# A change to a kernel

A Trainium2 kernel in raw Bass. Each change is traced through the code before it is run; then its result is given, and at the end why.

## The inputs

From the reference program:

~~~python
D_MODEL = 1024
BATCH = 1
SEQ = 256
DEPTH = 4
N_MIXERS = 3
SB_HEADS = 16
SB_HEAD_DIM = D_MODEL // SB_HEADS
SB_BLOCK = 128
SSD_EXPAND = 2
SSD_D_INNER = SSD_EXPAND * D_MODEL
SSD_HEAD_DIM = 64
SSD_HEADS = SSD_D_INNER // SSD_HEAD_DIM
SSD_GROUPS = 8
SSD_HPG = SSD_HEADS // SSD_GROUPS
SSD_STATE = 128
SSD_CONV = 4
SSD_CHUNK = 128
SSD_CONV_DIM = SSD_D_INNER + 2 * SSD_GROUPS * SSD_STATE
SSD_IN_DIM = SSD_D_INNER + SSD_CONV_DIM + SSD_HEADS
SSD_NORM_GROUP = SSD_D_INNER // SSD_GROUPS
SC_WIDTH = 3
D_FF = 2816
RMS_EPS = 1e-6
N_SB_LAYERS = (DEPTH + 2) // 3
N_SSD_LAYERS = (DEPTH + 1) // 3
N_SC_LAYERS = DEPTH // 3
kernel_name = "hybrid_sb_ssd_shortconv_macaron"
_drawn_inputs = setup_inputs
def setup_inputs(seed: int = 0) -> dict:
    key = jax.random.key(seed)
    ks = jax.random.split(key, 24)
    f32 = jnp.float32
    def wn(k, shape, fan_in):
        return jax.random.normal(k, shape, f32) * (fan_in ** -0.5)
    def gain(k, shape):
        return 1.0 + 0.01 * jax.random.normal(k, shape, f32)
    dt0 = jnp.exp(jax.random.uniform(ks[14], (N_SSD_LAYERS, SSD_HEADS), f32)
                  * (np.log(0.1) - np.log(0.001)) + np.log(0.001))
    dt_bias = dt0 + jnp.log(-jnp.expm1(-dt0))
    return {
        "x": jax.random.normal(ks[0], (BATCH, SEQ, D_MODEL), f32),
        "ffn1_norm": gain(ks[1], (DEPTH, D_MODEL)),
        "ffn1_w_gu": wn(ks[2], (DEPTH, D_MODEL, 2 * D_FF), D_MODEL),
        "ffn1_w_down": wn(ks[3], (DEPTH, D_FF, D_MODEL), D_FF),
        "mix_norm": gain(ks[4], (DEPTH, D_MODEL)),
        "ffn2_norm": gain(ks[5], (DEPTH, D_MODEL)),
        "ffn2_w_gu": wn(ks[6], (DEPTH, D_MODEL, 2 * D_FF), D_MODEL),
        "ffn2_w_down": wn(ks[7], (DEPTH, D_FF, D_MODEL), D_FF),
        "sb_w_qkv": wn(ks[8], (N_SB_LAYERS, D_MODEL, 3 * D_MODEL), D_MODEL),
        "sb_w_o": wn(ks[9], (N_SB_LAYERS, D_MODEL, D_MODEL), D_MODEL),
        "ssd_w_in": wn(ks[10], (N_SSD_LAYERS, D_MODEL, SSD_IN_DIM), D_MODEL),
        "ssd_conv_w": wn(ks[11], (N_SSD_LAYERS, SSD_CONV, SSD_CONV_DIM), SSD_CONV),
        "ssd_conv_b": 0.01 * jax.random.normal(ks[12], (N_SSD_LAYERS, SSD_CONV_DIM), f32),
        "ssd_dt_bias": dt_bias,
        "ssd_a_log": jnp.log(jax.random.uniform(ks[15], (N_SSD_LAYERS, SSD_HEADS), f32, 1.0, 16.0)),
        "ssd_d": gain(ks[16], (N_SSD_LAYERS, SSD_HEADS)),
        "ssd_norm": gain(ks[17], (N_SSD_LAYERS, SSD_D_INNER)),
        "ssd_w_out": wn(ks[18], (N_SSD_LAYERS, SSD_D_INNER, D_MODEL), SSD_D_INNER),
        "sc_w_in": wn(ks[19], (N_SC_LAYERS, D_MODEL, 3 * D_MODEL), D_MODEL),
        "sc_conv_w": wn(ks[20], (N_SC_LAYERS, SC_WIDTH, D_MODEL), SC_WIDTH),
        "sc_w_out": wn(ks[21], (N_SC_LAYERS, D_MODEL, D_MODEL), D_MODEL),
        "final_norm": gain(ks[22], (D_MODEL,)),
    }
def setup_inputs(seed=0):
    import zlib
    import numpy as np
    out = dict(_drawn_inputs(seed))
    spreads = {}
    factors = {'ffn1_norm': 5.483,
     'mix_norm': 2.973,
     'ffn2_norm': 7.427,
     'ssd_conv_b': 26.811,
     'ssd_d': 64.0,
     'ssd_norm': 56.256,
     'final_norm': 31.819}
    for name, (base, spread) in spreads.items():
        noise = np.random.default_rng([zlib.crc32(name.encode()), seed]).standard_normal(out[name].shape)
        drawn = base * np.exp(spread * noise) if base else spread * noise
        out[name] = __import__('jax').numpy.asarray(drawn.astype(out[name].dtype))
    for name, factor in factors.items():
        out[name] = (out[name] * factor).astype(out[name].dtype)
    return out
~~~

## The kernel

This version passes the check below. Parts that the changes do not touch are left out, as marked.

~~~python
from contextlib import ExitStack
import concourse.bass as bass
from concourse import mybir
F32 = mybir.dt.float32
F32R = mybir.dt.float32r
ACT = mybir.ActivationFunctionType
ALU = mybir.AluOpType
P = 128
SEQ, D, DFF = 256, 1024, 2816
HALVES = SEQ // P
KD = D // P
NB = D // 512
QUARTERS = NB * HALVES
# ... lines 14 to 28 left out
PHASES = [("ffn", 0, 0), ("attention", 0, 0), ("ffn", 0, 1),
          ("ffn", 1, 0), ("ssd", 1, 0), ("ffn", 1, 1),
          ("ffn", 2, 0), ("conv", 2, 0), ("ffn", 2, 1),
          ("ffn", 3, 0), ("attention", 3, 1), ("ffn", 3, 1)]
BLOCKS = {"ffn": 3 * GROUPS, "attention": 4 + 8 + 4, "ssd": 1 + 8 + 16 + 8, "conv": 16 + 4}
def at(value, step=None, per_step=0):
    return value if step is None else step * per_step + value
def build_trunk(nc, x, ffn1_norm, ffn1_w_gu, ffn1_w_down, mix_norm, ffn2_norm, ffn2_w_gu,
# ... lines 37 to 40 left out
    for kind, _, _ in PHASES:
# ... lines 42 to 44 left out
    n_phases = len(PHASES)
    def nth(kind, p):
        return sum(1 for k, _, _ in PHASES[:p] if k == kind)
    def before(p, **per_phase):
        return sum(per_phase.get(k, 0) for k, _, _ in PHASES[:p])
    def rows_before(p):
        return before(p, ffn=1, attention=1, conv=1)
    def raw_base(p):
        return before(p, ssd=3 * SSD_G, conv=2 * KD)
    def chan_base(p):
        return before(p, ssd=4 * SSD_G, conv=KD)
    def tap_base(p):
        return before(p, ssd=3 * 4 * SSD_G, conv=SC_W * KD)
# ... lines 58 to 60 left out
        return before(p, conv=KD)
    def mt_base(p):
        return before(p, attention=4, ssd=SSD_G, conv=KD)
    def mtp_base(p):
        return before(p, attention=4, ssd=SSD_G)
# ... lines 66 to 70 left out
    def out_blocks(kind):
        return {"attention": (12, 2), "ssd": (25, 4), "conv": (16, 2)}[kind]
    def rows(w, r0, nr, c0, nc_):
        return w[r0:r0 + nr * P, c0:c0 + nc_].rearrange("(k p) c -> p k c", p=P)
    def mixer_block(kind, index, i):
        if kind == "attention":
# ... lines 77 to 84 left out
            kh, n = divmod(i - 12, NB)
            return [(0, 512, 4, 512, rows(wo, 512 * kh, 4, 512 * n, 512))]
        if kind == "ssd":
# ... lines 88 to 99 left out
            kq, n = divmod(i - 25, NB)
# ... lines 101 to 106 left out
        kh, n = divmod(i - 16, NB)
        return [(0, 512, 4, 512, rows(wout, 512 * kh, 4, 512 * n, 512))]
    def block_columns(n):
        p = max(q for q in range(n_phases) if base[q] <= n)
        kind, i = PHASES[p][0], n - base[p]
        if kind == "ssd" and i == 0:
# ... lines 113 to 115 left out
    for p, (kind, _, index) in enumerate(PHASES):
# ... lines 117 to 129 left out
    with ctx:
# ... lines 131 to 133 left out
        def sem(name):
            return ctx.enter_context(nc.semaphore(name))
# ... lines 136 to 138 left out
        x_res = sb("x_res", [P, HALVES, D])
# ... lines 140 to 148 left out
        ident = sb("ident", [P, P])
# ... lines 150 to 157 left out
        rstd = sb("rstd", [P, 2])
        half_rstd = sb("half_rstd", [P, 2])
        rstd_diag = sb("rstd_diag", [P, HALVES, P])
# ... lines 161 to 172 left out
        xn = area(HALVES * D).rearrange("p (h c) -> p h c", h=HALVES)
# ... lines 174 to 178 left out
        v_sb = area(HALVES * D, True).rearrange("p (h c) -> p h c", h=HALVES)
# ... lines 180 to 191 left out
        z_sb = area(HALVES * SSD_INNER).rearrange("p (h c) -> p h c", h=HALVES)
# ... lines 193 to 204 left out
        bu = area(2 * SEQ).rearrange("p (b t) -> p b t", b=2)
        rstd_squared = area(SEQ)
        dt_bias_bc = sb("dt_bias_bc", [P, SSD_HEADS])
        a_log_bc = sb("a_log_bc", [P, SSD_HEADS])
        d_bc = sb("d_bc", [P, SSD_HEADS])
        dts = sb("dts", [P, 9, CH])
        acum = sb("acum", [P, CH])
        e_off = sb("e_off", [P, SSD_HEADS])
        to_end = sb("to_end", [P, SSD_HEADS])
        yss = sb("yss", [P, 2])
        yms = sb("yms", [P, 4])
        yrstd = sb("yrstd", [P, 2])
        bank = [ctx.enter_context(nc.psum_tensor(f"bank{i}", [P, 512], F32)) for i in range(8)]
        up = bank[4:6]
        tb = bank[6:8]
        def acc(i):
            return bank[i]
        stage_in = [sem(f"stage_in{i}") for i in range(STAGE_SLOTS)]
# ... lines 223 to 229 stand in the diff
        gain_in = sem("gain_in")
        out_done = sem("out_done")
        const_zero = sem("const_zero")
        const_done = sem("const_done")
        par_ps = sem("par_ps")
        par_sb = sem("par_sb")
        acc_ready = sem("acc_ready")
        x_updated = sem("x_updated")
        sq_done = sem("sq_done")
# ... lines 239 to 244 stand in the diff
        xt_ps = sem("xt_ps")
        xg_done = sem("xg_done")
        xt_hi_done = sem("xt_hi_done")
        xt_lo_done = sem("xt_lo_done")
        gate_normed = sem("gate_normed")
        silu_done = sem("silu_done")
        gated = sem("gated")
        ht_hi_done = sem("ht_hi_done")
        ht_lo_done = sem("ht_lo_done")
        mt_ps = sem("mt_ps")
        mt_src = sem("mt_src")
        mt_hi_done = sem("mt_hi_done")
        mt_lo_done = sem("mt_lo_done")
        squared_done = sem("squared_done")
        u_normed = sem("u_normed")
        xd_done = sem("xd_done")
        z_silu = sem("z_silu")
        v_ps, v_done = sem("v_ps"), sem("v_done")
# ... lines 263 to 283 left out
        def acc_wait(eng, p, i):
            kind = PHASES[p][0]
            if i == 3:
                eng.wait_ge(block_used, base[p + 1])
            elif kind == "ffn":
                eng.wait_ge(acc_ready, before(p, ffn=3, attention=2, ssd=2, conv=2) + i + 1)
            elif i == 1:
                eng.wait_ge(block_used, base[p + 1] - 1)
            else:
                eng.wait_ge(acc_ready, before(p, ffn=3, attention=2, ssd=2, conv=2) + i // 2 + 1)
        def gains(p):
            kind, layer, which = PHASES[p]
            first = 4 * KD if kind != "ffn" else gain_of[("ffn", which)]
            return first + KD * layer
        TAPS = N_NORM
        YNORM = N_NORM + N_TAP
        CBIAS = YNORM + SSD_INNER // P
        SCTAPS = CBIAS + SSD_CONV_DIM // P
        @block.sync
# ... lines 303 to 309 stand in the diff
            def load_mixer_vectors():
                sp.dma_start(par_rows[0:N_TAP, 1, :], ssd_conv_w[0].rearrange("w (k c) -> (w k) c", c=P)).then_inc(par_in, 16)
                sp.dma_start(par_rows[0:16, 2, :], ssd_norm.rearrange("l (k c) -> (l k) c", c=P)).then_inc(par_in, 16)
                sp.dma_start(par_rows[16:48, 2, :], ssd_conv_b.rearrange("l (k c) -> (l k) c", c=P)).then_inc(par_in, 16)
                sp.dma_start(par_rows[48:72, 2, :], sc_conv_w[0].rearrange("w (k c) -> (w k) c", c=P)).then_inc(par_in, 16)
            def free_slot(n, step=None):
                if n >= STAGE_SLOTS:
                    sp.wait_ge(lo_done, at(n - STAGE_SLOTS + 1, step, LOOP_BLOCKS))
            def ffn_cols(g, step):
                return FFN_W * g if step is None else step * (2 * FFN_W) + FFN_W * g
            def load_gate_up(p, g, kh, n, step=None):
                free_slot(n, step)
                _, layer, which = PHASES[p]
                w = (ffn1_w_gu, ffn2_w_gu)[which][layer, 512 * kh:512 * (kh + 1), :].rearrange("(k p) c -> p k c", p=P)
                dst = stage[n % STAGE_SLOTS][:, :].rearrange("p (k c) -> p k c", k=4)
                for part in range(2):
                    c0 = ffn_cols(g, step) + DFF * part
                    sp.dma_start(dst[:, :, FFN_W * part:FFN_W * (part + 1)],
                                 w[:, :, bass.ds(c0, FFN_W)]).then_inc(stage_in[n % STAGE_SLOTS], 16)
            def load_down(p, g, n, step=None):
                free_slot(n, step)
                _, layer, which = PHASES[p]
                w = (ffn1_w_down, ffn2_w_down)[which][layer]
                for j in range(2):
                    r0 = ffn_cols(g, step) + P * j
                    sp.dma_start(stage[n % STAGE_SLOTS][:, D * j:D * (j + 1)],
                                 w[bass.ds(r0, P), :]).then_inc(stage_in[n % STAGE_SLOTS], 16)
            def load_group(p, g, step=None):
                load_gate_up(p, g, 0, blk_a(p, g), step)
# ... lines 339 to 347 stand in the diff
            for p, (kind, layer, index) in enumerate(PHASES):
                if kind == "ffn":
                    for g in range(0 if p > 0 else 1, LOOP_FROM):
                        load_group(p, g)
                    with sp.Fori(0, (LOOP_TO - LOOP_FROM) // 2) as step:
                        for g in (LOOP_FROM, LOOP_FROM + 1):
                            load_group(p, g, step)
                    load_group(p, GROUPS - 1)
                    load_down(p, GROUPS - 1, blk_d(p, GROUPS - 1))
                else:
                    for i in range(BLOCKS[kind]):
                        n = base[p] + i
                        free_slot(n)
                        for c0, cols, k, width, src in mixer_block(kind, index, i):
                            dst = stage[n % STAGE_SLOTS][:, 0:k * width].rearrange("p (k c) -> p k c", k=k)
                            sp.dma_start(dst[:, :, c0:c0 + cols], src).then_inc(stage_in[n % STAGE_SLOTS], 16)
            sp.dma_start(final_gain, final_norm.rearrange("(a d) -> a d", a=1).to_broadcast([P, D])).then_inc(gain_in, 16)
            for h in range(HALVES):
                sp.wait_ge(xn_done, h + 1)
                sp.dma_start(out[0, h * P:(h + 1) * P, :], xn[:, h, :]).then_inc(out_done, 16)
            sp.wait_ge(out_done, 16 * HALVES)
        @block.gpsimd
        def _(pool):
            pool.memset(ident[:, :], 0.0).then_inc(const_zero, 1)
            pool.wait_ge(const_zero, 1)
            pool.affine_select(out=ident[:, :], in_=ident[:, :], compare_op=ALU.not_equal, fill=1.0,
# ... lines 374 to 381 left out
            pool.wait_ge(const_zero, 8)
            pool.affine_select(out=upper[:, :], in_=upper[:, :], compare_op=ALU.is_ge, fill=0.0,
                               base=0, pattern=[[1, P]], channel_multiplier=-1).then_inc(const_done, 1)
            pool.affine_select(out=neg_lower[:, :], in_=neg_lower[:, :], compare_op=ALU.is_ge, fill=0.0,
                               base=0, pattern=[[-1, P]], channel_multiplier=1).then_inc(const_done, 1)
            pool.affine_select(out=keep[:, :], in_=keep[:, :], compare_op=ALU.is_gt, fill=0.0,
                               base=0, pattern=[[1, P]], channel_multiplier=-1).then_inc(const_done, 1)
            pool.affine_select(out=bar[:, :], in_=bar[:, :], compare_op=ALU.is_gt, fill=-1e30,
                               base=0, pattern=[[1, P]], channel_multiplier=-1).then_inc(const_done, 1)
            pool.dma_start(dt_bias_bc[:, :], ssd_dt_bias.to_broadcast([P, SSD_HEADS])).then_inc(bc_in, 16)
            pool.dma_start(a_log_bc[:, :], ssd_a_log.to_broadcast([P, SSD_HEADS])).then_inc(bc_in, 16)
            pool.dma_start(d_bc[:, :], ssd_d.to_broadcast([P, SSD_HEADS])).then_inc(bc_in, 16)
            def root(mean, t, result, step_sem, first, done, scale):
                pool.tensor_scalar(t[:, 2:4], mean, scale, EPS, ALU.mult, ALU.add).then_inc(step_sem, 1)
                pool.wait_ge(step_sem, first)
                pool.tensor_tensor(result, t[:, 2:4], neg_half[:, :], ALU.pow).then_inc(done, 1)
            def phase_rstd(p):
                pool.wait_ge(sq_done, QUARTERS * (p + 1))
# ... lines 400 to 406 stand in the diff
                    elif p >= 1:
                        pool.wait_ge(row_ps, rows_before(p))
                    for h in range(HALVES):
                        pool.tensor_scalar(rstd_diag[:, h, :], ident[:, :], rstd[:, h:h + 1], None,
                                           ALU.mult).then_inc(diag_done, 1)
                    pool.tensor_scalar(half_rstd[:, :], rstd[:, :], 0.5, None, ALU.mult).then_inc(diag_done, 1)
            for p in range(n_phases + 1):
                phase_rstd(p)
                if p < n_phases and PHASES[p][0] == "ssd":
                    def y_root(g):
                        pool.wait_ge(y_act, 2 * (g + 1))
                        root(yss[:, :], yms, yrstd[:, :], y_pool, g + 1, y_rstd, 1.0 / (SSD_INNER // SSD_G))
                    for g in range(SSD_G):
                        if g >= 1:
                            y_root(g - 1)
                        pool.wait_ge(tok_dve, 2 * g + 1)
                        pool.wait_ge(decay_done, 2 * g + 2)
                        for c in range(2):
                            d = decay[:, g, c, :, :]
                            pool.tensor_tensor(d, d, cb[:, c:c + 1, :].to_broadcast([P, SSD_HPG, P]),
                                               ALU.mult).then_inc(wdec_done, 1)
                    y_root(SSD_G - 1)
        @block.scalar
        def _(act):
            def split(n, step=None):
                if n >= total:
                    return
                s, q, c = n % STAGE_SLOTS, n % SPLIT_SLOTS, block_columns(n)
                act.wait_ge(stage_in[s], at(loaded[n], step, 2 * LOOP_BLOCKS // STAGE_SLOTS * 16))
                if n >= SPLIT_SLOTS:
                    act.wait_ge(block_used, at(n - SPLIT_SLOTS + 1, step, LOOP_BLOCKS))
                act.activation(w_hi[q][:, 0:c], stage[s][:, 0:c], ACT.Copy).then_inc(hi_done, 1)
            def entry(p):
                kind = PHASES[p][0] if p < n_phases else None
# ... lines 441 to 447 stand in the diff
                                   accum_out=ss[:, i:i + 1]).then_inc(sq_done, 1)
                def x_hi(i):
                    h, n = i % 2, i // 2
                    act.wait_ge(xg_done, QUARTERS * p + i + 1)
                    act.activation(xt_hi[:, 4 * n:4 * (n + 1), h * P:(h + 1) * P],
                                   xg[:, i, :].rearrange("p (k t) -> p k t", k=4),
                                   ACT.Copy).then_inc(xt_hi_done, 1)
                if kind is None or kind == "ssd":
# ... lines 456 to 461 stand in the diff
                if p == 0:
                    x_hi(0)
                    x_hi(1)
                    split(1)
                square(0)
                square(1)
                if p > 0:
                    x_hi(0)
                    x_hi(1)
                square(2)
                x_hi(2)
                square(3)
                x_hi(3)
            def rstd_row_copy(p):
                act.wait_ge(row_ps, rows_before(p) + 1)
                act.activation(rstd_row[:, :], tb[1][:, 0:SEQ], ACT.Copy).then_inc(row_done, 1)
            def ffn(p):
                f = nth("ffn", p)
# ... lines 480 to 482 left out
                def hidden_hi(g, step=None):
                    act.wait_ge(gated, at(GROUPS * f + g + 1, step, 2))
                    act.activation(hidden_pair(g)[0], hid.rearrange("p (j t) -> p j t", j=2),
                                   ACT.Copy).then_inc(ht_hi_done, 1)
                def group(g, step=None):
# ... lines 488 to 490 left out
                    if g == 0 and p == 0:
                        act.wait_ge(par_ps, 2)
                        act.activation(par[:, N_NORM:], tb[0][:, 0:N_TAP + N_REST], ACT.Copy).then_inc(par_sb, 1)
# ... lines 494 to 509 left out
            def attention(p):
                a = nth("attention", p)
# ... lines 512 to 518 left out
                for n in range(NB):
                    for h in range(HALVES):
                        if h == 0:
                            act.wait_ge(v_ps, NB * a + n + 1)
                        else:
                            act.wait_ge(block_used, b0 + 2 * n + 2)
                        act.activation(v_sb[:, h, 512 * n:512 * (n + 1)], bank[4 + 2 * n + h][:, :],
                                       ACT.Copy, scale=rstd[:, h:h + 1]).then_inc(v_done, 1)
# ... lines 527 to 531 left out
                def o_copy(j):
                    act.wait_ge(o_ps, 4 * a + j + 1)
                    act.activation(o_sb[:, :, :], tb[1][:, :].rearrange("p (h c) -> p h c", h=2),
                                   ACT.Copy).then_inc(o_done, 1)
                def o_hi(j):
                    act.wait_ge(mt_ps, mtp_base(p) + j + 1)
                    act.activation(mt_hi[:, 2 * j:2 * j + 2, :], tb[0][:, :].rearrange("p (j t) -> p j t", j=2),
                                   ACT.Copy).then_inc(mt_hi_done, 1)
                for j in range(4):
                    split(b0 + 8 + 2 * j)
                    for m in range(HEADS_PER_J):
                        h = HEADS_PER_J * j + m
                        H = HEADS * a + h
                        act.wait_ge(z_ps, H + 1)
                        act.activation(z_abs[:, h % 2, :], up[h % 2][:, 0:384], ACT.Abs).then_inc(abs_done, 1)
                        act.wait_ge(abs_done, H + 1)
                        act.activation(z_exp[:, h % 2, :], z_abs[:, h % 2, :], ACT.Exp, scale=-1.0).then_inc(exp_done, 1)
                        act.wait_ge(exp_done, H + 1)
# ... lines 550 to 556 stand in the diff
                        if j >= 1 and m == 3:
                            o_hi(j - 1)
# ... lines 559 to 565 stand in the diff
                split(b0 + 2)
                act.add_instruction(mybir.InstLoadActFuncSet(
                    act_func_set_id=LOG_EXP_SET, name=nc.get_next_instruction_name(),
                    engine=mybir.EngineType.Activation))
                def small_vectors():
                    act.wait_ge(cum2_ps, 1)
                    act.activation(acum[:, :], tb[1][:, 0:CH], ACT.Copy).then_inc(dt_act, 1)
                    act.wait_ge(dt_act, 5)
                    act.activation(e_off[:, :], acum[:, SSD_HEADS:CH], ACT.Exp).then_inc(dt_act, 1)
                    act.wait_ge(dt_dve, 10)
                    act.activation(to_end[:, :], dts[:, 7, 0:SSD_HEADS], ACT.Exp).then_inc(dt_act, 1)
                act.wait_ge(dt_dve, 1)
                act.activation(dts[:, 1, :], dts[:, 0, :], ACT.Abs).then_inc(dt_act, 1)
                act.wait_ge(dt_act, 1)
                act.activation(dts[:, 2, :], dts[:, 1, :], ACT.Exp, scale=-1.0).then_inc(dt_act, 1)
                act.wait_ge(dt_act, 2)
                act.activation(dts[:, 3, :], dts[:, 2, :], ACT.Ln, bias=1.0).then_inc(dt_act, 1)
                act.wait_ge(bc_in, 48)
                act.activation(dts[:, 8, 0:SSD_HEADS], a_log_bc[:, :], ACT.Exp).then_inc(dt_act, 1)
                split(b0 + 3)
                def z_copy(n):
                    for h in range(HALVES):
# ... lines 588 to 591 left out
                        act.activation(z_sb[:, h, 512 * n:512 * (n + 1)], up[h][:, :], ACT.Copy).then_inc(zz_done, 1)
# ... lines 593 to 606 left out
                def conv_first(g, c):
# ... lines 608 to 615 left out
                    act.activation(chan[:, c, :], bank[c][:, 0:SEQ], ACT.Identity,
                                   bias=par[:, CBIAS + k:CBIAS + k + 1], scale=par[:, t:t + 1]).then_inc(tap_first, 1)
# ... lines 618 to 625 left out
                def y_squares(g):
                    act.wait_ge(y_step, 5 * (g + 1))
                    for h in range(HALVES):
                        act.activation(y_sq[:, h, :], y_sb[:, h, :], ACT.Square,
                                       accum_out=yss[:, h:h + 1]).then_inc(y_act, 1)
                def y_scale(g):
                    act.wait_ge(y_rstd, g + 1)
                    for h in range(HALVES):
                        act.activation(y_sb[:, h, :], y_sb[:, h, :], ACT.Copy, scale=yrstd[:, h:h + 1])\
                           .then_inc(y_done, 1)
                def y_hi(g):
                    act.wait_ge(mt_ps, mtp_base(p) + g + 1)
                    for c in range(2):
                        k = YNORM + 2 * g + c
                        last = act.activation(mt_hi[:, 2 * g + c, :], up[0][:, c * SEQ:(c + 1) * SEQ], ACT.Copy,
                                              scale=par[:, k:k + 1])
# ... lines 642 to 644 left out
                for g in range(SSD_G):
# ... lines 646 to 650 left out
                    act.activation(b_tok, tb[1][:, 256:384], ACT.Copy).then_inc(tok_act, 1)
# ... lines 652 to 657 left out
                    act.activation(h_prev, up[1][:, 0:256], ACT.Copy).then_inc(hp_done, 1)
# ... lines 659 to 671 left out
            def conv_mixer(p):
# ... lines 673 to 675 left out
                def bu_hi(j):
                    act.wait_ge(mt_src, src_base(p) + j + 1)
                    act.activation(mt_hi[:, j, :], bu[:, j % 2, :], ACT.Copy).then_inc(mt_hi_done, 1)
                for j in range(KD):
# ... lines 680 to 685 left out
                    act.activation(u_sb[:, b, :], ch[:, b, :], ACT.Copy, scale=par[:, t:t + 1]).then_inc(tap_first, 1)
# ... lines 687 to 693 left out
            act.activation(par[:, 0:N_NORM], tb[0][:, 0:N_NORM], ACT.Copy).then_inc(par_sb, 1)
            split(0)
            for p, (kind, _, _) in enumerate(PHASES):
                entry(p)
                {"ffn": ffn, "attention": attention, "ssd": ssd, "conv": conv_mixer}[kind](p)
            entry(n_phases)
        @block.vector
        def _(dve):
            def split(n, step=None):
                if n >= total:
                    return
                s, q, c = n % STAGE_SLOTS, n % SPLIT_SLOTS, block_columns(n)
                dve.wait_ge(hi_done, at(n + 1, step, LOOP_BLOCKS))
                dve.tensor_tensor(w_lo[q][:, 0:c], stage[s][:, 0:c], w_hi[q][:, 0:c].bitcast(F32),
                                  ALU.subtract).then_inc(lo_done, 1)
            def by_column(columns, rest):
                return columns.unsqueeze(2).to_broadcast([P, columns.shape[1], rest])
            def update(p, i):
                kind = PHASES[p][0]
                h, n = i % 2, i // 2
# ... lines 714 to 720 stand in the diff
                kind = PHASES[p][0] if p < n_phases else None
                def upd(i):
                    if p >= 1:
                        update(p - 1, i)
                def gain(i):
                    n = i // 2
                    dve.wait_ge(xt_ps, QUARTERS * p + i + 1)
                    dve.tensor_tensor(xg[:, i, :].rearrange("p (k t) -> p k t", k=4),
                                      tb[i % 2][:, :].rearrange("p (k t) -> p k t", k=4),
                                      by_column(par[:, gains(p) + 4 * n:gains(p) + 4 * (n + 1)], P),
                                      ALU.mult).then_inc(xg_done, 1)
                def lo(i):
                    h, n = i % 2, i // 2
                    dve.wait_ge(xt_hi_done, QUARTERS * p + i + 1)
                    t = (slice(None), slice(4 * n, 4 * (n + 1)), slice(h * P, (h + 1) * P))
                    dve.tensor_tensor(xt_lo[t], xg[:, i, :].rearrange("p (k t) -> p k t", k=4),
                                      xt_hi[t].bitcast(F32), ALU.subtract).then_inc(xt_lo_done, 1)
                if kind is not None:
                    upd(0)
                    upd(1)
                    if kind == "ssd":
# ... lines 742 to 744 left out
                    if kind != "ssd":
# ... lines 746 to 750 left out
                    if kind != "ssd":
# ... lines 752 to 754 left out
                    if kind != "ssd":
# ... lines 756 to 759 left out
                    if kind == "ssd":
# ... lines 761 to 764 left out
                dve.wait_ge(rstd_done, p + 1)
                dve.wait_ge(gain_in, 16)
                for h in range(HALVES):
                    dve.scalar_tensor_tensor(xn[:, h, :], x_res[:, h, :], rstd[:, h:h + 1], final_gain,
                                             ALU.mult, ALU.mult).then_inc(xn_done, 1)
            def ffn(p):
                f = nth("ffn", p)
                def gate_rstd(g, step=None):
                    dve.wait_ge(block_used, at(blk_b(p, g) + 1, step, LOOP_BLOCKS))
                    if g == 0:
                        dve.wait_ge(row_done, rows_before(p) + 1)
# ... lines 776 to 805 left out
            def attention(p):
                a, b0 = nth("attention", p), base[p]
# ... lines 808 to 827 left out
                    dve.tensor_tensor(mt_lo[:, 2 * j:2 * j + 2, :], tb[0][:, :].rearrange("p (j t) -> p j t", j=2),
                                      mt_hi[:, 2 * j:2 * j + 2, :].bitcast(F32), ALU.subtract).then_inc(mt_lo_done, 1)
                dve.wait_ge(row_done, rows_before(p) + 1)
                for c in range(4):
                    qk_scale(0, c)
                for j in range(4):
                    split(b0 + 8 + 2 * j)
                    for m in range(HEADS_PER_J):
                        h = HEADS_PER_J * j + m
                        H = HEADS * a + h
                        if h >= 1:
                            weigh(h - 1)
                        dve.wait_ge(ln_done, H + 1)
                        dve.scalar_tensor_tensor(softplus[:, h % 2, :], up[h % 2][:, 0:384], 0.0,
                                                 z_ln[:, h % 2, :], ALU.max, ALU.add).then_inc(sp_step, 1)
                        dve.wait_ge(sp_step, HEADS * 2 * a + 2 * h + 1)
                        diag = softplus[:, h % 2, :].rearrange("p (b c) -> p b c", b=3)[:, 0:3:2, :]
                        dve.tensor_tensor(diag, diag, keep[:, :].unsqueeze(1).to_broadcast([P, 2, P]),
# ... lines 846 to 858 stand in the diff
                dve.wait_ge(semaphore, value)
            def ssd(p):
                b0 = base[p]
                split(b0 + 2)
                row = lambda k: dts[:, k, :]
                both = lambda v: v.unsqueeze(1).to_broadcast([P, 2, SSD_HEADS])
                pair = lambda v: v.rearrange("p (c h) -> p c h", c=2)
                dve.wait_ge(block_used, b0 + 1)
                dve.wait_ge(bc_in, 48)
                dve.tensor_tensor(pair(row(0)), pair(bank[0][:, 0:CH]), both(dt_bias_bc[:, :]), ALU.add).then_inc(dt_dve, 1)
                dve.wait_ge(dt_act, 3)
                chain(dt_dve, 2, dve.tensor_scalar(row(4), row(2), 1.0, None, ALU.add))
                chain(dt_dve, 3, dve.tensor_scalar(row(5), row(4), 1.0, None, ALU.subtract))
                chain(dt_dve, 4, dve.tensor_tensor(row(1), row(2), row(5), ALU.subtract))
                chain(dt_dve, 5, dve.reciprocal(row(2), row(4)))
                chain(dt_dve, 6, dve.tensor_tensor(row(5), row(1), row(2), ALU.mult))
                chain(dt_dve, 7, dve.scalar_tensor_tensor(row(4), row(0), 0.0, row(3), ALU.max, ALU.add))
                chain(dt_dve, 8, dve.tensor_tensor(row(6), row(4), row(5), ALU.add))
# ... lines 877 to 930 left out
                for g in range(SSD_G):
# ... lines 932 to 937 left out
                    for h in range(HALVES):
# ... lines 939 to 965 left out
            def conv_mixer(p):
# ... lines 967 to 972 left out
                for j in range(KD):
# ... lines 974 to 976 left out
                    if j == 0:
                        dve.wait_ge(row_done, rows_before(p) + 1)
# ... lines 979 to 992 left out
                    dve.wait_ge(u_normed, nth("conv", p) * KD + j + 1)
# ... lines 994 to 1001 left out
            for p, (kind, _, _) in enumerate(PHASES):
# ... lines 1003 to 1005 left out
                {"ffn": ffn, "attention": attention, "ssd": ssd, "conv": conv_mixer}[kind](p)
            entry(n_phases)
        @block.tensor
        def _(pe):
# ... lines 1010 to 1012 left out
            def x_stationary(out_, x_, w, passes, start, stop):
                for a, b in passes:
                    mm = pe.matmul(out_, x_[a], w[b], start=start and (a, b) == (0, 0), stop=stop and (a, b) == (1, 0))
                return mm
            def w_stationary(out_, x_, w, passes, start, stop):
                for a, b in passes:
                    mm = pe.matmul(out_, w[b], x_[a], start=start and (a, b) == (0, 0), stop=stop and (a, b) == (1, 0),
                                   skip_group_check=True)
                return mm
            def block_in(n, step=None):
                pe.wait_ge(lo_done, at(n + 1, step, LOOP_BLOCKS))
            def w_pair(n, c0, cols):
                q = n % SPLIT_SLOTS
                return w_hi[q][:, c0:c0 + cols], w_lo[q][:, c0:c0 + cols]
            def x_pair(k, t0=0, tokens=SEQ):
                return xt_hi[:, k, t0:t0 + tokens], xt_lo[:, k, t0:t0 + tokens]
            def transpose_entry(p, i):
                if p >= n_phases:
# ... lines 1031 to 1043 stand in the diff
                    if PHASES[p][0] == "ssd":
                        mm = pe.matmul(out_, xk, rstd_diag[:, h, :], start=True, stop=True)
                    else:
                        mm = pe.transpose(out_, xk, ident[:, :])
                mm.then_inc(xt_ps, 1)
            def entry_early(p, i):
                if p < n_phases and PHASES[p][0] != "ssd" and i >= 1:
                    transpose_entry(p, i - 1)
            def entry_rest(p):
                if p == 0 or PHASES[p][0] == "ssd":
                    for i in range(QUARTERS - 1):
                        transpose_entry(p, i)
                if PHASES[p][0] == "ssd":
                    entry_last(p)
            def entry_last(p):
                transpose_entry(p, QUARTERS - 1)
# ... lines 1060 to 1066 stand in the diff
                mm.then_inc(row_ps, 1)
            def ffn(p):
                f = nth("ffn", p)
                def gate_up(g, kh, step=None):
                    n = (blk_a, blk_b)[kh](p, g)
                    block_in(n, step)
                    if g == 0:
                        pe.wait_ge(xt_hi_done, QUARTERS * p + 2 * kh + 2)
                    elif g == 1 and kh == 0:
                        pe.wait_ge(par_sb, 2)
                        pe.wait_ge(row_done, rows_before(p) + 1)
                    elif kh == 0:
                        pe.wait_ge(gated, at(GROUPS * f + g - 1, step, 2))
                    for passes in parts_of(g == 0):
                        if passes == PASSES[2:]:
                            pe.wait_ge(xt_lo_done, QUARTERS * p + 2 * kh + 2)
                        for c in range(4):
# ... lines 1084 to 1124 left out
            def out_part(p, kq, nb, h, ks=range(4)):
                kind = PHASES[p][0]
                first, nk = out_blocks(kind)
                n, i = base[p] + first + NB * kq + nb, 2 * nb + h
# ... lines 1129 to 1143 left out
            def out_projection(p, from_kq=0):
                for kq in range(from_kq, out_blocks(PHASES[p][0])[1]):
                    for nb in range(NB):
                        for h in range(HALVES):
# ... lines 1148 to 1154 left out
            def attention(p):
                a, b0 = nth("attention", p), base[p]
                for nb in range(NB):
                    for kh in range(2):
# ... lines 1159 to 1162 left out
                        else:
                            pe.wait_ge(row_done, rows_before(p) + 1)
                        for passes in parts_of(nb == 0):
                            if passes == PASSES[2:]:
                                pe.wait_ge(xt_lo_done, QUARTERS * p + 2 * kh + 2)
                            for h in range(HALVES):
# ... lines 1169 to 1224 left out
                def o_transpose(j):
# ... lines 1226 to 1228 left out
                    for c in range(2):
                        for h in range(HALVES):
                            mm = pe.transpose(tb[0][:, c * SEQ + h * P:c * SEQ + (h + 1) * P],
                                              o_sb[:, h, c * P:(c + 1) * P], ident[:, :])
# ... lines 1233 to 1262 left out
            def ssd(p):
                b0 = base[p]
                block_in(b0)
                for h in range(HALVES):
# ... lines 1267 to 1284 left out
                for nb in range(4):
                    for kh in range(2):
                        n = b0 + 1 + 2 * nb + kh
                        block_in(n)
                        for h in range(HALVES):
# ... lines 1290 to 1318 left out
                def x_to_tokens(g):
# ... lines 1320 to 1324 left out
                    for h in range(HALVES):
                        for c in range(2):
                            mm = pe.transpose(tb[0][:, 256 * h + P * c:256 * h + P * (c + 1)],
                                              chan[:, c, h * P:(h + 1) * P], ident[:, :])
                    mm.then_inc(tok_ps, 1)
                def scores(g):
# ... lines 1331 to 1334 left out
                    pe.transpose(tb[1][:, 256:384], chan[:, 2, 0:P], ident[:, :]).then_inc(tok_ps, 1)
# ... lines 1336 to 1352 left out
                def carried(g):
                    pe.wait_ge(hp_done, g + 1)
                    pe.matmul(up[1][:, 256:512], chan[:, 3, P:SEQ], h_prev, start=True, stop=True)
                def y_transpose(g):
                    pe.wait_ge(y_done, 2 * (g + 1))
                    for c in range(2):
                        for h in range(HALVES):
                            mm = pe.transpose(up[0][:, c * SEQ + h * P:c * SEQ + (h + 1) * P],
                                              y_sb[:, h, c * P:(c + 1) * P], ident[:, :])
                    mm.then_inc(mt_ps, 1)
                for s in range(8):
                    xbc_slice(0, s)
                for g in range(SSD_G):
                    def stream(slices):
                        for s in slices:
                            if g + 1 < SSD_G:
                                xbc_slice(g + 1, s)
                            elif s % 2 == 0:
# ... lines 1371 to 1379 stand in the diff
                    if g >= 1:
                        y_transpose(g - 1)
                    stream((6,))
                    carried(g)
                    stream((7,))
                    diagonal(g)
                for nb in range(NB):
                    for h in range(HALVES):
                        out_part(p, 1, nb, h)
                y_transpose(SSD_G - 1)
                out_projection(p, 2)
            def conv_mixer(p):
                b0 = base[p]
                for j in range(KD):
                    if j == 1:
                        pe.wait_ge(row_done, rows_before(p) + 1)
                    if j >= 2:
                        pe.wait_ge(mt_src, src_base(p) + j - 1)
# ... lines 1398 to 1416 left out
            def to_channels(rows_, c0):
                for r, n_rows, c in rows_:
                    mm = pe.transpose(tb[0][:, c - c0:c - c0 + n_rows], par_rows[0:n_rows, r, :],
                                      ident[0:n_rows, 0:n_rows])
# ... lines 1421 to 1428 left out
            for p, (kind, _, _) in enumerate(PHASES):
                entry_rest(p)
                {"ffn": ffn, "attention": attention, "ssd": ssd, "conv": conv_mixer}[kind](p)
# ... lines 1432 to 1448 left out
~~~

## The check

Each version is built for the chip and then run in the instruction-level simulator with its race detector on. The run must end, and the outputs must be finite and agree with the reference within bounds. A version can fail by a data race, a semaphore race, a deadlock, NaN or inf, wrong values, a read of memory that it has not written, or a refusal by the build. The simulator fills memory that was never written with NaN and refuses most reads of bytes that still belong to an earlier tile. The race detector takes semaphore waits and drains, with what follows from them, as order. Queue order serves between TensorE's matmuls and transposes, except in the row-tile case below; on another engine it does not order a compute instruction's write after an earlier compute instruction's read, whatever the distance. It also counts as data races, when nothing orders them, two engines on one PSUM bank and 32-partition quadrant, reads included; two matmuls from different row tiles of one tiling mode into one bank and quadrant; and two Pool instructions in which different Q7 cores both read or both write the same 16 partitions, the cores being counted from each operand's start partition. A wait on an engine's compute instruction covers its earlier compute instructions. Most reads of SBUF or PSUM bytes last written under another tensor's name are refused, padding included.

## Change 1, to the kernel above

~~~diff
--- before.py
+++ after.py
@@ -223,7 +223,7 @@
         hi_done = sem("hi_done")
         lo_done = sem("lo_done")
         block_used = sem("block_used")
-        x_in = sem("x_in")
+        x_in = [sem(f"x_in{n}") for n in range(NB)]
         norms_in = sem("norms_in")
         par_in = sem("par_in")
         bc_in = sem("bc_in")
@@ -239,6 +239,7 @@
         rms_step = sem("rms_step")
         rstd_done = sem("rstd_done")
         diag_done = sem("diag_done")
+        ssd_diag = sem("ssd_diag")
         row_ps = sem("row_ps")
         row_done = sem("row_done")
         xn_done = sem("xn_done")
@@ -303,7 +304,7 @@
         def _(sp):
             def load_x(n):
                 cols = slice(512 * n, 512 * (n + 1))
-                sp.dma_start(x_res[:, :, cols], x[0].rearrange("(h p) c -> p h c", p=P)[:, :, cols]).then_inc(x_in, 16)
+                sp.dma_start(x_res[:, :, cols], x[0].rearrange("(h p) c -> p h c", p=P)[:, :, cols]).then_inc(x_in[n], 16)
             def load_norms():
                 for r0, src in ((0, ffn1_norm), (32, mix_norm), (64, ffn2_norm)):
                     sp.dma_start(par_rows[r0:r0 + 32, 0, :], src.rearrange("l (k c) -> (l k) c", c=P)).then_inc(norms_in, 16)
@@ -339,9 +340,9 @@
                 load_gate_up(p, g, 1, blk_b(p, g), step)
                 if g >= 1:
                     load_down(p, g - 1, blk_d(p, g - 1), step)
-            load_x(0)
             load_norms()
             load_gate_up(0, 0, 0, blk_a(0, 0))
+            load_x(0)
             load_x(1)
             load_gate_up(0, 0, 1, blk_b(0, 0))
             load_mixer_vectors()
@@ -400,7 +401,7 @@
                 pool.tensor_tensor(ms[:, 0:2], ss[:, 0:2], ss[:, 2:4], ALU.add).then_inc(rms_step, 1)
                 pool.wait_ge(rms_step, 2 * p + 1)
                 root(ms[:, 0:2], ms, rstd[:, :], rms_step, 2 * p + 2, rstd_done, 1.0 / D)
-                if p < n_phases:
+                if p < n_phases and PHASES[p][0] != "ssd":
                     pool.wait_ge(rstd_done, p + 1)
                     if p >= 1 and PHASES[p - 1][0] == "ssd":
                         pool.wait_ge(xt_ps, QUARTERS * p)
@@ -441,7 +442,7 @@
                 def square(i):
                     h, n = i % 2, i // 2
                     if p == 0:
-                        act.wait_ge(x_in, 16 * (n + 1))
+                        act.wait_ge(x_in[n], 16)
                     else:
                         act.wait_ge(x_updated, QUARTERS * (p - 1) + i + 1)
                     act.activation(squares[:, i, :], x_res[:, h, 512 * n:512 * (n + 1)], ACT.Square,
@@ -456,6 +457,10 @@
                     for i in range(QUARTERS):
                         square(i)
                     if kind == "ssd":
+                        act.wait_ge(rstd_done, p + 1)
+                        for h in range(HALVES):
+                            act.activation(rstd_diag[:, h, :], ident[:, :], ACT.Copy,
+                                           scale=rstd[:, h:h + 1]).then_inc(ssd_diag, 1)
                         for i in range(QUARTERS):
                             x_hi(i)
                     return
@@ -550,7 +555,7 @@
                         act.activation(z_ln[:, h % 2, :], z_exp[:, h % 2, :], ACT.Ln, bias=1.0).then_inc(ln_done, 1)
                         if h >= 1:
                             attend(h - 1)
-                        if m == 1:
+                        if m == 1 and j < 3:
                             split(b0 + 9 + 2 * j)
                         if j >= 1 and m == 2:
                             o_copy(j - 1)
@@ -559,7 +564,7 @@
                 attend(HEADS - 1)
                 o_copy(3)
                 o_hi(3)
-                for i in (16, 17):
+                for i in (15, 16, 17):
                     split(b0 + i)
             def ssd(p):
                 b0 = base[p]
@@ -714,7 +719,7 @@
                 acc_wait(dve, p, i)
                 xq = x_res[:, h, 512 * n:512 * (n + 1)]
                 if kind == "ffn" and i == 0:
-                    dve.wait_ge(diag_done, 3 * (p + 1))
+                    dve.wait_ge(diag_done, 3 * (rows_before(p) + 1))
                 dve.scalar_tensor_tensor(xq, acc(i)[:, :], half_rstd[:, h:h + 1] if kind == "ffn" else 1.0, xq,
                                          ALU.mult, ALU.add).then_inc(x_updated, 1)
             def entry(p):
@@ -846,13 +851,14 @@
                                           ALU.mult).then_inc(sp_done, 1)
                         if j >= 1 and m == 3:
                             o_lo(j - 1)
-                        if m == 2:
+                        if m == 2 and j < 3:
                             split(b0 + 9 + 2 * j)
                         if j < 3 and m >= 2:
                             qk_scale(j + 1, 2 * m - 4)
                             qk_scale(j + 1, 2 * m - 3)
                 weigh(HEADS - 1)
                 o_lo(3)
+                split(b0 + 15)
                 split(b0 + 16)
             def chain(semaphore, value, instruction):
                 instruction.then_inc(semaphore, 1)
@@ -1031,13 +1037,13 @@
                     return
                 h, n = i % 2, i // 2
                 if p == 0:
-                    pe.wait_ge(x_in, 16 * (n + 1))
+                    pe.wait_ge(x_in[n], 16)
                 else:
                     pe.wait_ge(x_updated, QUARTERS * (p - 1) + i + 1)
                 if i >= 2:
                     pe.wait_ge(xg_done, QUARTERS * p + i - 1)
                 if PHASES[p][0] == "ssd":
-                    pe.wait_ge(diag_done, 3 * p + 2)
+                    pe.wait_ge(ssd_diag, 2 * nth("ssd", p) + h + 1)
                 for k in range(4):
                     xk = x_res[:, h, 512 * n + k * P:512 * n + (k + 1) * P]
                     out_ = tb[i % 2][:, k * P:(k + 1) * P]
@@ -1060,7 +1066,7 @@
             def rstd_to_row(p):
                 if p == 0:
                     pe.wait_ge(const_done, 5)
-                pe.wait_ge(diag_done, 3 * p + 2)
+                pe.wait_ge(diag_done, 3 * rows_before(p) + 2)
                 pe.wait_ge(xg_done, QUARTERS * (p + 1))
                 for h in range(HALVES):
                     mm = pe.matmul(tb[1][:, h * P:(h + 1) * P], ones[:, :], rstd_diag[:, h, :], start=True, stop=True)
@@ -1371,9 +1377,9 @@
                                 i = s // 2
                                 pe.wait_ge(tap_done, tap_count(p, g, i, 3))
                                 out_part(p, 0, i // 2, i % 2)
-                    stream((0, 1, 2))
+                    stream((0, 1))
                     x_to_tokens(g)
-                    stream((3,))
+                    stream((2, 3))
                     scores(g)
                     stream((4, 5))
                     state(g)
~~~

### Trace

1. The hunks in order.
- `x_in` becomes a list of NB = 2 semaphores.
- `ssd_diag` is a new semaphore.
- `load_x(n)` increments `x_in[n]`.
- SP issues `load_x(0)` after the norms and block `blk_a(0,0)`.
- Pool's diagonal and `half_rstd` block skips the ssd phase.
- ACT `square` waits on `x_in[n]`.
- ACT `entry` writes `rstd_diag` for ssd.
- ACT and DVE move `split(b0 + 15)` of attention to the tail.
- DVE `update` and PE `rstd_to_row` count `diag_done` by `rows_before`.
- PE `transpose_entry` waits on `x_in[n]` and on `ssd_diag`.
- PE ssd moves slice 2 behind `x_to_tokens`.

2. `x_in`. Each semaphore gets one DMA of 16, and `square(i)` and `transpose_entry(0,i)` wait `x_in[n], 16` with n = i // 2. Quarters 0 and 1 read columns 0..511, which `load_x(0)` writes; quarters 2 and 3 read 512..1023, from `load_x(1)`. The DMA page says only the full 16 means all data landed, and with one DMA per semaphore no other transfer can fill the count. Printed waits on `x_in` are all converted; a use in an omitted line cannot be seen. DVE's first write to `x_res` comes after PE results that descend from both waits.

3. SP order. Does the earlier stage load block on anything? `free_slot` waits only when n >= STAGE_SLOTS, and blk_a(0,0) is the first block. Nothing ahead of `load_x(0)` waits for x, so it is issued. The order of blocks among themselves is unchanged, so the `loaded` values still fit.

4. `diag_done` counts. Pool now adds 3 per non-ssd phase. `rows_before(p)` counts ffn, attention and conv.
- p = 0: values 1..3; PE waits 3*0 + 2 = 2; DVE waits 3.
- p = 3: rows_before = 3, so PE waits 11, DVE 12; Pool reaches 12.
- p = 4 (ssd): no increments.
- p = 5: rows_before = 4, so PE waits 14, DVE 15; Pool goes 13, 14, 15.
- p = 11: rows_before = 10, so PE waits 32, DVE 33; eleven non-ssd phases give 33.

The first two increments of each phase are the two diagonals and the third is `half_rstd`, matching both waits.

5. New ACT write of `rstd_diag` at p = 4. RAW on `rstd`: `act.wait_ge(rstd_done, 5)` follows Pool's pow of phase 4. `ident`: Pool filled it earlier on the same queue, and that wait covers Pool's earlier instructions. WAR against PE's `rstd_to_row(3)`: its matmuls increment `row_ps`, and `rstd_row_copy(3)` on ACT waits `row_ps, rows_before(3) + 1` = 4. Its call stands in an omitted line, but DVE and PE both need its `row_done` in phase 3, and it is an ACT instruction of that phase, ahead of `entry(4)`. The earlier Pool write of the diagonal precedes that matmul through `diag_done` 11. So WAW is ordered too.

6. Readers of the ACT diagonal. PE waits `2 * nth("ssd", 4) + h + 1`: 1 for h = 0, 2 for h = 1, and the ACT loop increments in h order. Two increments are all that exist and all that is asked. The multiply is 1.0 * rstd or 0 * rstd, as Pool computed. `ACT.Copy` with a `[P,1]` scale is an SBUF-to-SBUF ACTIVATE, which ScalarE may do.

7. Reuse afterwards. At p = 5 Pool writes `rstd_diag`; the branch for a preceding ssd waits `xt_ps, QUARTERS * p` = 20, all sixteen earlier quarters plus the four of phase 4. ACT write → `ssd_diag` → PE → `xt_ps` → Pool orders both WAR and WAW.

8. The removed Pool wait `rstd_done, 5`. It used to keep pow's read of `ms[:, 2:4]` and its write of `rstd` ahead of phase 5's rewrite; queue order on Pool does not order a write after an earlier read. Is there another path? ACT waits `rstd_done` 5 in `entry(4)`, then squares phase 5, and Pool waits `sq_done` 24 before touching `ms`. That closes it. ACT's own read of `rstd` precedes those squares as well, so phase 5's write of `rstd` is safe.

9. `half_rstd` is no longer refreshed in phase 4. `update` reads it only when kind is "ffn", and phase 5 writes it before the wait for 15. DVE's reads in `update(3)` precede `x_updated`, then ACT's squares, then `sq_done`, so Pool's next write follows them.

10. Is there a cycle in `entry(4)`? ACT: four squares need `x_updated` 16; Pool needs `sq_done` 20; ACT diagonal; PE transposes; DVE gain; ACT `x_hi`. `x_hi(0)` already depended on `rstd_done` through the old diagonal, so ACT waits for nothing new in kind. The chain runs one way.

11. `split(b0 + 15)`. ACT order becomes 8, 9, 10, 11, 12, 13, 14, then 15, 16, 17; DVE becomes ..., 13, 14, 15, 16. Both stay consecutive, so `hi_done` n + 1 still names block n, and the DVE `lo_done` sequence keeps order. Block 15 is the output weight with kh = 1, n = 1. Who needs it? PE's `out_part(p, 1, 1, h)`. The new position is behind `o_hi(3)`, which waits `mt_ps` from `o_transpose(3)`. A deadlock follows if PE demands block 15 before `o_transpose(3)`, for example by a partial `ks` call. The order there stands in lines 1233 to 1262, omitted. The full contraction of kq = 1 needs the heads of j = 3, so a whole `out_part` of block 15 belongs after `o_transpose(3)`. The printed ssd pattern keeps the last transpose ahead of the last projection blocks. `ks` leaves a residue of doubt, but no printed call passes it.

12. Slots for block 15: `block_used` asked is b0 + 15 - SPLIT_SLOTS + 1, lower than what 16 and 17 already ask at the same place, so it adds no stronger wait. SP's `free_slot` for later blocks is merely delayed; DVE releases 15 right after `o_lo(3)`.

13. `x_to_tokens(g)` ahead of slice 2. It transposes `chan[:, 0:2]` into `tb[0]`. For the last g, even s gives channel i = s // 2, so slice 2 waits `tap_done` for channel 1. Could that wait have been what protected the read of `chan[:, 1]`? Lines 1320 to 1324 stand before its transposes and are omitted; their waits cannot be read. `tap_done` marks the convolution taps, while the tokens need the finished channel, so a wait of its own is the likelier content. Slices 2 and 3 are group g + 1's, so `x_to_tokens(g)` needs no result of theirs.

14. Weighing. The counts, `rstd_diag` handover and Pool's lost wait all close on printed lines. Two places rest on omitted lines: a possible early demand for block 15 (deadlock), and a possible missing wait in `x_to_tokens` (race). Neither is shown by a printed line; the deadlock ranks first. The riskiest new access is ACT's write of `rstd_diag`, closed by `row_ps` before it and by `pool.wait_ge(xt_ps, QUARTERS * p)` after it. The forecast is a pass.

Verdict before the run: it passes the check (chance of passing: 71 in 100).

### Result

The version passed the check.

## Why change 1 passed

A near version failed with a semaphore race:

~~~text
SemaphoreRace: PE (I-5661) waits for semaphore $106 x_in >= 16, which can be met by SP (I-57) (incremented it to 16) and also by SP (I-58) (incremented it to 32): on hardware the wait may pass after either.
~~~

From that version to this one:

~~~diff
--- before.py
+++ after.py
@@ -224,5 +224,5 @@
         lo_done = sem("lo_done")
         block_used = sem("block_used")
-        x_in = sem("x_in")
+        x_in = [sem(f"x_in{n}") for n in range(NB)]
         norms_in = sem("norms_in")
         par_in = sem("par_in")
@@ -305,5 +305,5 @@
             def load_x(n):
                 cols = slice(512 * n, 512 * (n + 1))
-                sp.dma_start(x_res[:, :, cols], x[0].rearrange("(h p) c -> p h c", p=P)[:, :, cols]).then_inc(x_in, 16)
+                sp.dma_start(x_res[:, :, cols], x[0].rearrange("(h p) c -> p h c", p=P)[:, :, cols]).then_inc(x_in[n], 16)
             def load_norms():
                 for r0, src in ((0, ffn1_norm), (32, mix_norm), (64, ffn2_norm)):
@@ -443,5 +443,5 @@
                     h, n = i % 2, i // 2
                     if p == 0:
-                        act.wait_ge(x_in, 16 * (n + 1))
+                        act.wait_ge(x_in[n], 16)
                     else:
                         act.wait_ge(x_updated, QUARTERS * (p - 1) + i + 1)
@@ -1038,5 +1038,5 @@
                 h, n = i % 2, i // 2
                 if p == 0:
-                    pe.wait_ge(x_in, 16 * (n + 1))
+                    pe.wait_ge(x_in[n], 16)
                 else:
                     pe.wait_ge(x_updated, QUARTERS * (p - 1) + i + 1)
~~~

The place that could most easily break is the pair of x loads. The change puts `load_x(0)` directly before `load_x(1)` on SP with no wait between, so both transfers can be in flight together. The line that keeps this right is `x_in = [sem(f"x_in{n}") for n in range(NB)]`, with `.then_inc(x_in[n], 16)` and the waits `x_in[n], 16` on ACT and PE. Each semaphore then has one DMA.

The near version has one `x_in`. Its message says PE's wait for 16 can be met by I-57 (to 16) and also by I-58 (to 32), likely `load_x(0)` and `load_x(1)`. The versions differ only in those lines.

The rule comes from the message and from the Trainium skill's DMA page: two DMAs in flight must not share a semaphore on which a wait for part of their total can be met by either's increment, because the later one's engine completions can fill the count.

The passing kernel also shares `x_in`, with three norm loads and two weight loads between the x loads. No printed wait orders them there. What spared it in the simulator is not shown by the printed lines.

The `diag_done` counts by `rows_before` and the `ssd_diag` handover also hold.

The trace in hindsight. The forecast was right. Step 2 decided it: one 16-count DMA per semaphore, with the page's full-count rule; it did not say that step 3's reordering puts the two x loads back to back. The recounts agree: PE waits 2, 11, 14, 32 and DVE 3, 12, 15, 33 on `diag_done`; `xt_ps` 20; `sq_done` 24; block 15 is kh = 1, n = 1. Steps 11 and 13 rested on left-out lines and likelihood: when PE asks for block 15, and what `x_to_tokens` waits on. The pass settles both for the simulator; step 5 also placed the call of `rstd_row_copy` in an omitted line, bounded by printed waits.

To carry over. When a change moves DMA loads next to each other, check whether they share a completion semaphore on which a consumer waits for part of the total; if so, and if that wait can be met by one load's increment and also by another's, give each such transfer its own, or wait for the total.
